# A change to a kernel

A Trainium2 kernel in raw Bass. Each change is traced through the code before it is run; then its result is given, and at the end why.

## The inputs

From the reference program:

~~~python
D_MODEL = 1024
BATCH = 1
SEQ = 256
DEPTH = 4
N_MIXERS = 3
N_A = (DEPTH + 2) // 3
N_B = (DEPTH + 1) // 3
N_C = DEPTH // 3
ATTN_GROUPS = ((128, 1), (512, 4), (2048, 16))
N_GROUPS = len(ATTN_GROUPS)
HEADS_PER_GROUP = 16
HEAD_DIM = 64
ROT_DIM = HEAD_DIM // 4
ROPE_THETA = 500000.0
QKV_WIDTH = 3 * N_GROUPS * HEADS_PER_GROUP * HEAD_DIM
ATTN_OUT_WIDTH = HEADS_PER_GROUP * HEAD_DIM
SC_WIDTH = 3
CONF_CONV_WIDTH = 31
FFN_DIM = 2816
FFN_CONV_WIDTH = 3
EPS_RMS = 1e-6
EPS_LN = 1e-5
NEG_INF = -1e30
DEPTH_2 = 1
N_META = 16
A_HEADS = 4
A_DK = 64
A_DV = 2 * A_DK
B_HEADS = 4
B_DQ = 128
B_DC = 256
B_DV = 128
IDX_HEADS = 8
IDX_DIM = 64
IDX_TOPK_MAX = 256
REL_BUCKETS = 32
REL_MAX_DIST = 128
N_BIAS_HEADS = A_HEADS + B_HEADS
D_FF = 2816
Q_BLOCK = 128
EPS = 1e-6
A_SCALE = A_DK ** -0.5
B_SCALE = B_DC ** -0.5
N_IN = sum(IN_SIZES)
IN_SPLITS = [int(v) for v in np.cumsum(IN_SIZES)[:-1]]
D_MIX = A_HEADS * A_DV + B_HEADS * B_DV
_drawn_inputs = setup_inputs
def setup_inputs(seed=0):
    out = dict(first_inputs(seed))
    for name, value in second_inputs(seed + 1).items():
        if name != "x":
            out[name + "_2"] = value
    return out
def setup_inputs(seed=0):
    import zlib
    import numpy as np
    out = dict(_drawn_inputs(seed))
    spreads = {}
    factors = {'cc_b_pw1': 7.819,
     'cc_b_dw': 3.794,
     'cc_ln_b': 7.971,
     'cc_b_pw2': 4.695,
     'rel_bias_2': 5.611,
     'ffn1_norm_2': 8.0,
     'mix_norm_2': 7.46,
     'a_q_norm_2': 8.0,
     'a_k_norm_2': 8.0,
     'a_lambda_q2_2': 26.448,
     'a_lambda_k2_2': 22.84,
     'a_subln_2': 200.0,
     'b_kv_norm_2': 8.0,
     'b_q_norm_2': 8.0,
     'ffn2_norm_2': 23.109,
     'a_lambda_q1_2': 8.0,
     'a_lambda_k1_2': 8.0}
    for name, (base, spread) in spreads.items():
        noise = np.random.default_rng([zlib.crc32(name.encode()), seed]).standard_normal(out[name].shape)
        drawn = base * np.exp(spread * noise) if base else spread * noise
        out[name] = __import__('jax').numpy.asarray(drawn.astype(out[name].dtype))
    for name, factor in factors.items():
        out[name] = (out[name] * factor).astype(out[name].dtype)
    return out
~~~

## The kernel

This version passes the check below. Parts that the changes do not touch are left out, as marked.

~~~python
import math
from contextlib import ExitStack
import numpy as np
import concourse.bass as bass
from concourse import mybir
F32 = mybir.dt.float32
F32R = mybir.dt.float32r
BF16 = mybir.dt.bfloat16
I32 = mybir.dt.int32
ALU = mybir.AluOpType
ACT = mybir.ActivationFunctionType
AX = mybir.AxisListType.X
P = 128
SEQ = 256
META = 16
TW = SEQ + META
QT = SEQ // P
D = 1024
KD = D // P
FF = 2816
KF = FF // P
# ... lines 22 to 32 left out
N_BIAS = 8
BUCKETS = 32
SKEW = 400
# ... lines 36 to 46 left out
C_IDENT, C_BLK, C_FREQ, C_SIGN, C_HOT, C_CAUSAL = 0, 128, 256, 257, 258, 258 + SKEW
C_MASK = C_CAUSAL + TW
C_END = C_MASK + 1152
def constants():
# ... lines 51 to 58 left out
    half = BUCKETS // 2
    for i in range(SKEW - 1):
        n = TW - 1 - i
        if n < 0:
            b = BUCKETS
        elif n < half:
            b = n
        else:
            large = np.float32(np.log(np.float32(n) / np.float32(half))) / np.float32(math.log(128 / half))
            b = min(half + int(np.float32(large * np.float32(half))), BUCKETS - 1)
        c[b, C_HOT + i] = 1.0
# ... lines 70 to 79 left out
TABLES = {"ffn_in": ACT.Silu, "swiglu": ACT.Silu, "cc_in": ACT.Sigmoid, "qk": ACT.Exp}
class Phase:
    def __init__(self, kind, n, kts, src, c0=META, w=SEQ, gain=0, bias=None, scale=1.0, layer=0, no=0):
        self.kind, self.n, self.kts, self.src = kind, n, kts, src
        self.spb = len(kts)
        self.c0, self.w = c0, w
        self.gain, self.bias, self.scale, self.layer, self.no = gain, bias, scale, layer, no
        self.s0, self.base, self.before, self.prev, self.nxt = 0, {}, None, None, None
def param_rows():
    return [
        ("mix_norm_pre", DEPTH * KD), ("mix_norm_post", DEPTH * KD), ("ffn_norm_pre", DEPTH * KD),
        ("ffn_norm_post", DEPTH * KD), ("ffn_w_conv", DEPTH * 3 * 2 * KF), ("sc_w_conv", 3 * KD),
# ... lines 92 to 105 left out
def build(nc, A, out, upto=99):
# ... lines 107 to 114 left out
    phases = []
# ... lines 116 to 125 left out
    for l in range(DEPTH):
        kind = l % 3
        gain = dict(gain=col["mix_norm_post"] + l * KD)
        phases.append(Phase("prenorm", 0, [], None, gain=col["mix_norm_pre"] + l * KD, c0=META, w=SEQ))
        if kind == 0:
            wq, wo = A["attn_w_qkv"][l // 3], A["attn_w_o"][l // 3]
            phases.append(Phase("qk", 12, K8, cols(wq, (0, SW), (512, 512))))
            phases.append(Phase("v", 6, K8, cols(wq, (6144, 6144 + SW), (512, 512)), no=attn_no))
            phases.append(Phase("attention", 0, [], None, no=attn_no))
            attn_no += 1
            phases.append(Phase("out", 2, K8, cols(wo, (0, SW), (512, 512)), bias=None, **gain))
        elif kind == 1:
            wi, wo = A["sc_w_in"][0], A["sc_w_out"][0]
            phases.append(Phase("sc_ch", 4, K8, cols(wi, (D, 2 * D), (SW, SW))))
            phases.append(Phase("sc_b", 2, K8, cols(wi, (0, SW), (512, 512))))
            phases.append(Phase("out", 2, K8, cols(wo, (0, SW), (512, 512)), bias=None, **gain))
        else:
            wi, wo = A["cc_w_pw1"][0], A["cc_w_pw2"][0]
            phases.append(Phase("cc_in", 4, K8, cols(wi, (D, 0), (SW, SW))))
            phases.append(Phase("cc_mid", 0, [], None))
            phases.append(Phase("out", 2, K8, cols(wo, (0, SW), (512, 512)), bias=col["cc_b_pw2"], **gain))
        phases.append(Phase("postnorm", 0, [], None, gain=None))
        phases.append(Phase("prenorm", 0, [], None, gain=col["ffn_norm_pre"] + l * KD, c0=META, w=SEQ))
        phases.append(Phase("ffn_in", 11, K8, cols(A["ffn_w_in"][l], (0, FF), (SW, SW)), layer=l))
        phases.append(Phase("out", 2, K22, ffn_out(A["ffn_w_out"][l]), bias=None,
                            gain=col["ffn_norm_post"] + l * KD))
        phases.append(Phase("postnorm", 0, [], None))
    marks = [i for i, ph in enumerate(phases) if ph.kind == "postnorm"]
    def swiglu(tag, c0, w):
        phases.append(Phase("prenorm", 0, [], None, gain=col[tag + "_norm_2"], c0=c0, w=w))
        g, u = kmajor(A[tag + "_w_gate_2"][0]), kmajor(A[tag + "_w_up_2"][0])
        phases.append(Phase("swiglu", 11, K8, lambda i, j: (g, u)[j][:, :, bass.ds(i * SW, SW)], c0=c0, w=w))
        phases.append(Phase("add", 2, K22, ffn_out(A[tag + "_w_down_2"][0]), c0=c0, w=w, scale=0.5))
    swiglu("ffn1", 0, TW)
    phases.append(Phase("prenorm", 0, [], None, gain=col["mix_norm_2"], c0=0, w=TW))
    win = kmajor(A["w_in_2"][0])
    z_cols = [0, 512, 1536, 2304]
    phases.append(Phase("z", 4, K8, lambda i, j: win[:, :, z_cols[i] + j * SW:z_cols[i] + (j + 1) * SW]))
    phases.append(Phase("ckv", 1, K8, lambda i, j: win[:, :, 2048:2304] if j == 0 else win[:, :, 2816:2888]))
    phases.append(Phase("va", 1, K8, lambda i, j: win[:, :, 1024 + j * SW:1024 + (j + 1) * SW]))
    phases.append(Phase("mix2", 0, [], None))
    phases.append(Phase("add", 2, K8, cols(A["w_out_2"][0], (0, SW), (512, 512)), c0=META, w=SEQ, scale=1.0))
    swiglu("ffn2", META, SEQ)
    if upto < 8:
        phases = phases[:marks[upto] + 1]
    elif upto < 11:
        adds = [i for i, ph in enumerate(phases) if ph.kind == "add"]
        phases = phases[:adds[upto - 8] + 1]
    s = 0
    count = dict(t=KD, da=2, db=2, mid=0, pre=0, post=0, hid=0, hh=0, h=KD, fm=2, fs=2, tap=0, ssq=2)
    previous = None
    streams = []
    for ph in phases:
        ph.s0 = s
        ph.base = dict(count)
# ... lines 181 to 186 left out
        if ph.kind == "prenorm":
            count["pre"] += 1
        if ph.kind == "postnorm":
            count["post"] += 1
            count["h"] += KD
        ph.follows = None
        ph.before = previous
        if ph.kind in ("add", "postnorm"):
# ... lines 195 to 197 left out
        if ph.kind in ("ffn_in", "swiglu"):
            count["hid"] += KF
            count["hh"] += KF
        if ph.kind == "ffn_in":
            count["fm"] += KF
            count["fs"] += KF
            count["tap"] += 2 * KF
        if ph.kind in ("attention", "sc_b", "cc_mid"):
            count["hid"] += KD
        if ph.kind in ("sc_b", "cc_mid"):
            count["hh"] += KD
        if ph.kind == "mix2":
            count["hid"] += 4
        if ph.kind == "out":
            count["ssq"] += KD
    for ph, after in zip(phases, phases[1:]):
        ph.follows, after.prior = after.kind, ph
    for prev, ph in zip(streams, streams[1:]):
        prev.nxt, ph.prev = ph, prev
    final = Phase("end", 0, [], None)
    final.base, final.before = count, previous
    n_par_loads = par_loads()
    with ExitStack() as ctx:
        def sb(name, shape, dt=F32):
            return ctx.enter_context(nc.sbuf_tensor(name, shape, dt))
        def sem(name):
            return ctx.enter_context(nc.semaphore(name))
# ... lines 225 to 228 left out
        base = nc.sbuf_base
        where = [base]
# ... lines 231 to 234 left out
        TILE = TW * 4
        R_A = region(2 * KD * TILE)
        R_M = region(2 * KD * TILE)
        R_H = region(2 * KF * TILE)
        R_Q = region(48 * SEQ * 4)
        fence = sb("fence", [P, (where[0] - base) // 4])
        def put(name, shape, offset, dt=F32):
            return nc.alloc_sbuf_tensor_at(name, shape, dt, offset=offset)
        a_hi = put("a_hi", [P, KD, TW], R_A, F32R)
        a_lo = put("a_lo", [P, KD, TW], R_A + KD * TILE, F32R)
        m_out = put("m_out", [P, KD, TW], R_M)
        work = put("work", [P, KD, TW], R_M + KD * TILE)
        hid_hi = put("hid_hi", [P, KF, TW], R_H, F32R)
        hid_lo = put("hid_lo", [P, KF, TW], R_H + KF * TILE, F32R)
        qk = put("qk", [P, 48, SEQ], R_Q)
        v_tok = [put(f"v_tok{t}", [P, 3072], R_H + t * KF * TILE + KD * TILE) for t in range(2)]
        roped = [put(f"roped{j}", [P, 6, SEQ], R_H + j * KF * TILE) for j in range(2)]
        prob = [put("prob0", [P, 384], R_A + 12 * SEQ * 4),
                put("prob1", [P, 768], R_A + 12 * SEQ * 4 + 384 * 4)]
        o_tok = put("o_tok", [P, 2, D], R_M)
        probT = [put(f"probT{j}", [P, 384], R_M + 2 * D * 4 + j * 384 * 4) for j in range(3)]
        rope_c = put("rope_c", [P, 3, SEQ], R_M + 2 * D * 4 + 3 * 384 * 4)
        rope_s = sb("rope_s", [P, 3, SEQ])
        cv = put("cv", [P, 4, SEQ], R_Q)
        sg = put("sg", [P, 2, TW], R_Q + 4 * SEQ * 4)
        hs = put("hs", [P, 2, TW], R_Q + 4 * SEQ * 4 + 2 * TILE)
        ch = put("ch", [P, 4, SEQ], R_Q + 4 * SEQ * 4 + 4 * TILE)
        y_sc = put("y_sc", [P, KD, SEQ], R_Q + 4 * SEQ * 4 + 4 * TILE + 4 * SEQ * 4)
        gpad = put("gpad", [P, KD, PAD + SEQ], R_Q + 8192)
        cacc = put("cacc", [P, KD, SEQ], R_Q + 8192 + KD * (PAD + SEQ) * 4)
        diag = put("diag", [P, len(CC_PE) * TAPS, P], R_H)
# ... lines 266 to 276 stand in the diff
        qlat = put("qlat", [P, 8, SEQ], o2)
        c_tok = put("c_tok", [P, 3, 256], o2 + 8 * SEQ * 4)
        va = put("va", [P, 3, 512], o2 + 8 * SEQ * 4 + 3072)
        uk = put("uk", [P, 4, 256], o2 + 8 * SEQ * 4 + 3072 + 6144)
        uv = put("uv", [P, 8, P], o2 + 8 * SEQ * 4 + 3072 + 6144 + 4096)
        tmp1 = put("tmp1", [P, 14, TW], R_H + KD * TILE)
        tmp2 = put("tmp2", [P, 14, TW], R_H + KF * TILE + KD * TILE)
        y_out = put("y_out", [P, 2, D], R_Q)
# ... lines 285 to 287 left out
        ones = sb("ones", [P, P])
# ... lines 289 to 306 left out
        relb = small[0:BUCKETS + 1, 32:40]
        iwq = sb("iwq", [P, 16])
        mark = sb("mark", [P, 27])
        warm = sb("warm", [P, 64])
        st2 = sb("st2", [P, 16])
        top8 = sb("top8", [P, 8])
        ps = ctx.enter_context(nc.psum_tensor("ps", [P, 8, 512], F32))
        raw_landed = [sem(f"raw_landed{j}") for j in range(2)]
# ... lines 315 to 320 stand in the diff
        start_set, chain, lam_exp, cc_silu = sem("start_set"), sem("chain"), sem("lam_exp"), sem("cc_silu")
        relw_ready, rel_done, skew_ready, skew_stored, bias_landed = (
            sem("relw_ready"), sem("rel_done"), sem("skew_ready"), sem("skew_stored"), sem("bias_landed"))
        trig_ready, lprod_ready, lam_done, lam_ready, mask_ready = (
            sem("trig_ready"), sem("lprod_ready"), sem("lam_done"), sem("lam_ready"), sem("mask_ready"))
        arg_ready = sem("arg_ready")
        sq_ready, sum_done, std_ready, rstd_ready, an_ready, ahi_ready, a_ready = (
            sem("sq_ready"), sem("sum_done"), sem("std_ready"), sem("rstd_ready"), sem("an_ready"),
            sem("ahi_ready"), sem("a_ready"))
        h_ready, mh_ready = sem("h_ready"), sem("mh_ready")
        ssq_ready, post_sum, post_std, post_rstd = (
            sem("ssq_ready"), sem("post_sum"), sem("post_std"), sem("post_rstd"))
        tap_ready, silu_ready, hid_mul, hid_hi_ready, hid_ready = (
            sem("tap_ready"), sem("silu_ready"), sem("hid_mul"), sem("hid_hi_ready"), sem("hid_ready"))
        rope_in, rope_mid, rope_t1, rope_ready = sem("rope_in"), sem("rope_mid"), sem("rope_t1"), sem("rope_ready")
        sc_done = [sem(f"scores_done{q}") for q in range(2)]
        mx_ready = [sem(f"max_ready{q}") for q in range(2)]
        ex_ready = [sem(f"exp_ready{q}") for q in range(2)]
        rv_ready = [sem(f"rinv_ready{q}") for q in range(2)]
        pt_done = [sem(f"turned{j}") for j in range(3)]
        pt_copied = [sem(f"turned_copied{j}") for j in range(3)]
        o_done = [sem(f"o_done{q}") for q in range(2)]
        o_drained = [sem(f"o_drained{q}") for q in range(2)]
        oT_done, oT_hi = sem("oT_done"), sem("oT_hi")
        out_done, out_copied, out_stored = sem("out_done"), sem("out_copied"), sem("out_stored")
        cc_sum, cc_stat, cc_mu, cc_norm = sem("cc_sum"), sem("cc_stat"), sem("cc_mu"), sem("cc_norm")
        cc_tap_pool, diag_ready, cc_product, cc_drained = (
            sem("cc_tap_pool"), sem("diag_ready"), sem("cc_product"), sem("cc_drained"))
        u_landed, tap_mid, sc_tap, cc_tap, tables_ready = (
            sem("u_landed"), sem("tap_mid"), sem("sc_tap"), sem("cc_tap"), sem("tables_ready"))
        oa_clamped, oa_sq, oa_sum, oa_var, oa_root, oa_out = (
            sem("oa_clamped"), sem("oa_sq"), sem("oa_sum"), sem("oa_var"), sem("oa_root"), sem("oa_out"))
        oa_hi, ob_hi, ob_lo = sem("oa_hi"), sem("ob_hi"), sem("ob_lo")
        iw_done, iw_ready = sem("iw_done"), sem("iw_ready")
        ql_done, ql_copied, qn_ready = sem("ql_done"), sem("ql_copied"), sem("qn_ready")
        gn_sq, gn_sum, gn_std, gn_rstd, gn_out = (
            sem("gn_sq"), sem("gn_sum"), sem("gn_std"), sem("gn_rstd"), sem("gn_out"))
        ct_done, ct_copied = sem("ct_done"), sem("ct_copied")
        ix_done, ix_relu, ix_used, sel_ready = sem("ix_done"), sem("ix_relu"), sem("ix_used"), sem("sel_ready")
        s2_done, s2_biased, s2_max, s2_exp, s2_prob = (
            sem("s2_done"), sem("s2_biased"), sem("s2_max"), sem("s2_exp"), sem("s2_prob"))
        t2_done, t2_copied, ol_done, ol_copied, o2_done, o2_copied = (
            sem("t2_done"), sem("t2_copied"), sem("ol_done"), sem("ol_copied"), sem("o2_done"), sem("o2_copied"))
        scratch = nc.dram_tensor("skew_scratch", (P, N_BIAS, SKEW), F32, kind="Internal").ap()
# ... lines 365 to 369 left out
        def slot_free(eng, ph, i, j):
# ... lines 371 to 373 left out
            if j == 1:
                eng.wait_ge(tile_done, i * 4 + ph.base["t"])
            elif j == 0 and first:
                if ph.prev.spb == 2:
                    eng.wait_ge(tile_done, ph.base["t"] - 2)
                else:
                    eng.wait_ge(mid_used, ph.base["mid"])
            elif j == 0 and ph.spb == 2:
                eng.wait_ge(tile_done, i * 4 + (ph.base["t"] - 2))
            elif j == 0:
                eng.wait_ge(mid_used, i * 4 + ph.base["mid"])
            elif j == 4:
                eng.wait_ge(tile_done, i * 4 + (ph.base["t"] + 2))
            else:
                eng.wait_ge(mid_used, i * 4 + (ph.base["mid"] + {2: 1, 3: 2, 5: 3}[j]))
        def h_wait(eng, ph, k):
            b = ph.before
            if b is None:
                eng.wait_ge(h_ready, ph.base["h"] - KD + k + 1)
            elif k % 4 < 2:
                eng.wait_ge(drained_a, b.base["da"] + 2 * (k // 4) + k % 2 + 1)
            else:
                eng.wait_ge(drained_b, b.base["db"] + 2 * (k // 4) + k % 2 + 1)
# ... lines 397 to 418 left out
        norms += [([z[:, 16, :], z[:, 17, :]], ones, 1.0 / 256, [par[:, gc:gc + 1], par[:, gc + 1:gc + 2]])]
        norms += [([qlat[:, 2 * t, :], qlat[:, 2 * t + 1, :]], ones, 1.0 / 256,
                   [par[:, gl:gl + 1], par[:, gl + 1:gl + 2]]) for t in range(4)]
        tiles_before = [sum(len(x[0]) for x in norms[:n]) for n in range(len(norms) + 1)]
        def gn_squares(act, n):
            for k, src in enumerate(norms[n][0]):
# ... lines 425 to 435 left out
        def gn_sums(pe, n):
# ... lines 437 to 440 left out
            for k, src in enumerate(srcs):
# ... lines 442 to 445 left out
        def gn_scale(dve, n):
            srcs, _, _, gains = norms[n]
            w = srcs[0].shape[-1]
            dve.wait_ge(gn_std, n + 1)
            dve.wait_ge(gn_out, tiles_before[n])
            dve.reciprocal(rstd[:, 0:w], std[:, 0:w]).then_inc(gn_rstd, 1)
            dve.wait_ge(gn_rstd, n + 1)
# ... lines 453 to 458 stand in the diff
            act.activation(warm[:, loaded[0]:loaded[0] + 1], ident[:, 0:1], func)
        def combo(c):
            return (c % 8) // 4, c % 4
        def scores_count(c):
            return 2 * (c + 1) if c < 8 else 16 + (c - 7)
        def mix2_scalar(act, B):
            act.wait_ge(drained_b, B["db"])
            act.wait_ge(drained_a, B["da"])
            for n in range(8):
                act.wait_ge(ql_done, n + 1)
                act.copy(qlat[:, n, :], ps[:, n % 4, 0:SEQ]).then_inc(ql_copied, 1)
# ... lines 470 to 477 left out
            for k, (k0, kn) in enumerate(KT):
                act.wait_ge(ct_done, k + 1)
                act.copy(c_tok[0:kn, k, :], ps[0:kn, k, 0:256]).then_inc(ct_copied, 1)
# ... lines 481 to 495 left out
            def high_b(c):
                q, head = combo(c)
                act.wait_ge(o2_done, c + 1)
                act.copy(hid_hi[:, 4 + head, q * P:(q + 1) * P], ps[:, 5, 0:P]).then_inc(ob_hi, 1)
            exps(0)
            exps(1)
            for c in range(16):
# ... lines 503 to 508 left out
                act.copy(p2T[0:META, 0, :], ps[0:META, 6, 0:P])
                act.copy(p2T[:, 1:2 + q, :], ps[:, 6, P:(2 + q) * P].rearrange("p (k t) -> p k t", t=P)
# ... lines 511 to 515 left out
                if c < 8:
                    act.wait_ge(o2_done, c + 1)
                    act.copy(o_a[:, head, q * P:(q + 1) * P], ps[:, 5, 0:P]).then_inc(o2_copied, 1)
                else:
                    act.wait_ge(ol_done, c - 7)
                    act.wait_ge(o2_done, c)
                    act.copy(olT, ps[:, 7, 0:2 * P].rearrange("p (c t) -> p c t", c=2)).then_inc(ol_copied, 1)
# ... lines 523 to 530 left out
            for t in range(4):
                act.wait_ge(oa_out, t + 1)
                act.copy(hid_hi[:, t, 0:SEQ], o_a[:, t, :]).then_inc(oa_hi, 1)
# ... lines 534 to 633 left out
        def mix2_tensor(pe, B):
# ... lines 635 to 646 left out
            for k, (k0, kn) in enumerate(KT):
# ... lines 648 to 676 left out
            def turn(c):
# ... lines 678 to 680 left out
                for k, (k0, kn) in enumerate(KT[:2 + q]):
                    mm = pe.transpose(ps[0:kn, 6, k * P:(k + 1) * P], p2[c % 2][:, k0:k0 + kn], ident[:])
                mm.then_inc(t2_done, 1)
            def values(c):
# ... lines 685 to 687 left out
                if c < 8:
                    pe.wait_ge(o2_copied, c)
                    for k, (_, kn) in enumerate(kts):
# ... lines 691 to 695 left out
                for f in range(2):
                    for k, (_, kn) in enumerate(kts):
# ... lines 698 to 710 left out
            for c in range(16):
# ... lines 712 to 717 left out
                if 8 <= c < 12:
                    pe.wait_ge(oa_sq, c - 7)
                    pe.wait_ge(oa_var, c - 8)
                    pe.matmul(ps[:, 4, 0:SEQ], ones[:], work[:, c - 8, 0:SEQ], start=True, stop=True
                              ).then_inc(oa_sum, 1)
            project(15)
        def load_params(eng, share, landed):
            row, n = 0, 0
            for name, rows in param_rows():
                src = A[name]
# ... lines 728 to 747 left out
        def _(sp):
            xv = A["x"][0].rearrange("(t p) d -> p t d", p=P)
            sp.dma_start(ident[:], A["const"][:, C_IDENT:C_IDENT + P]).then_inc(ident_landed, 16)
            sp.dma_start(x_stage[:], xv).then_inc(x_landed, 16)
            sp.dma_start(m_stage[:], A["meta_tokens_2"]).then_inc(x_landed, 16)
            cst = A["const"]
# ... lines 754 to 760 stand in the diff
            load_params(sp, 0, par_landed)
            sp.wait_ge(start_set, 1)
            sp.dma_start(relb[0:BUCKETS, :], A["rel_bias_2"]).then_inc(rel_landed, 16)
            for ph in phases:
                if not ph.n:
                    continue
                if ph.kind == "ckv":
                    sp.wait_ge(skew_stored, 16)
                    sp.wait_ge(tile_done, ph.prior.base["t"])
                    skew = bass.AP(scratch.tensor, P - 1, [[N_BIAS * SKEW - 1, P], [SKEW, N_BIAS], [1, TW]])
                    sp.dma_start(m_out[:], skew).then_inc(bias_landed, 16)
# ... lines 772 to 777 stand in the diff
                        sp.wait_ge(lo_ready, i * ph.spb + (ph.s0 + j - 1))
                    sp.dma_start(slab_view(raw, ph, j), src).then_inc(raw_landed[j % 2], 16)
                if ph.kind in ("z", "cc_in"):
                    for i in range(ph.n):
                        for j in range(ph.spb):
                            load(i, j)
# ... lines 784 to 789 left out
                if ph.n > lo + 1:
                    with sp.Fori(lo, ph.n) as i:
# ... lines 792 to 794 left out
                    for j in range(ph.spb):
                        load(lo, j)
            sp.wait_ge(out_copied, 4)
            sp.dma_start(out[0].rearrange("(t p) d -> p t d", p=P), y_out[:]).then_inc(out_stored, 16)
            sp.wait_ge(out_stored, 16)
        @block.scalar
# ... lines 801 to 807 stand in the diff
                act.wait_ge(par_turned, j + 1)
                w = min(512, n_par - 512 * j)
                act.copy(par[:, 512 * j:512 * j + w], ps[:, 4 + j, 0:w]).then_inc(par_ready, 1)
            act.wait_ge(arg_ready, 2)
            act.activation(trig[4][:], trig[2][:], ACT.Sin).then_inc(trig_ready, 1)
            act.activation(trig[5][:], trig[3][:], ACT.Sin).then_inc(trig_ready, 1)
            act.wait_ge(lam_done, 1)
            act.activation(lexp, ps[:, 5, 0:2], ACT.Exp).then_inc(lam_exp, 1)
            def split_hi(ph, i, j):
                act.wait_ge(raw_landed[j % 2], (i * (ph.spb // 2) + (ph.s0 // 2 + j // 2 + 1)) * 16)
                slot_free(act, ph, i, j)
                act.copy(slab_view(w_hi, ph, j), slab_view(raw, ph, j)).then_inc(hi_ready, 1)
            def split_ahead(ph, i, is_last):
                if not is_last:
                    split_hi(ph, i + 1, 0)
                elif ph.nxt is not None:
                    split_hi(ph.nxt, 0, 0)
            split_hi(streams[0], 0, 0)
            for ph in phases:
                B = ph.base
                if ph.kind == "prenorm":
# ... lines 829 to 831 left out
                        act.activation(work[:, k, 0:w], h[:, k, c0:c0 + w], ACT.Square).then_inc(sq_ready, 1)
                    act.wait_ge(sum_done, n + 1)
                    act.activation(std[:, 0:w], ps[:, 4, 0:w], ACT.Sqrt, bias=eps_rms, scale=1.0 / D
                                   ).then_inc(std_ready, 1)
                    if ph.follows in TABLES:
                        load_table(act, TABLES[ph.follows])
# ... lines 838 to 854 stand in the diff
                        for j in range(4):
                            if j == 2:
                                split_ahead(ph, i, is_last)
                            act.wait_ge(tile_done, i * 4 + (B["t"] + j + 1))
                            if ph.kind == "qk":
                                o = qk[:, bass.ds(i * 4 + j, 1), :].rearrange("p a t -> p (a t)")
# ... lines 861 to 867 left out
                            act.copy(o, src).then_inc(drained_a if j < 2 else drained_b, 1)
                    bodies(act, ph.n, body)
                elif ph.kind == "attention":
                    a0 = HEADS * ph.no + 1
# ... lines 872 to 887 left out
                    def copy_turned(j, n):
                        act.wait_ge(pt_done[j], n + (a0 + 1))
                        act.wait_ge(o_done[min(j, 1)], n + a0)
                        act.copy(probT[j][:], ps[:, 3 + j, 0:384]).then_inc(pt_copied[j], 1)
# ... lines 892 to 908 left out
                    for k in range(KD):
                        act.wait_ge(oT_done, KD * ph.no + k + 1)
                        act.copy(hid_hi[:, k, 0:SEQ], ps[:, 4 + k % 4, 0:SEQ]).then_inc(oT_hi, 1)
                elif ph.kind == "out":
                    load_table(act, ACT.Sqrt)
                    def drain(i, j):
# ... lines 915 to 919 left out
                        if ph.bias is None:
# ... lines 921 to 955 left out
                elif ph.kind == "ffn_in":
                    taps = col["ffn_w_conv"] + ph.layer * 3 * 2 * KF
                    def first_tap(i, j):
# ... lines 959 to 963 left out
                        g = par[:, bass.ds(i * 2 + (taps + 2 * 2 * KF + (j % 2) + (j // 2) * KF), 1)]
# ... lines 965 to 997 left out
                elif ph.kind == "sc_b":
                    def body(i, is_last):
                        split_hi(ph, i, 1)
                        for j in range(4):
# ... lines 1002 to 1005 left out
                            act.copy(hid_hi[:, i * 4 + j, 0:SEQ], work[:, i * 4 + j, 0:SEQ]).then_inc(hid_hi_ready, 1)
                    for i in range(ph.n):
                        body(i, i == ph.n - 1)
                elif ph.kind == "cc_mid":
                    for t, k in enumerate(CC_PE):
# ... lines 1011 to 1015 left out
                    for t, k in enumerate(CC_PE):
# ... lines 1017 to 1020 left out
                    act.activation(std[:, 0:SEQ], ps[:, 4, 0:SEQ], ACT.Copy, scale=1.0 / D).then_inc(cc_mu, 1)
# ... lines 1022 to 1025 left out
                    act.activation(std[:, 0:SEQ], ps[:, 5, 0:SEQ], ACT.Sqrt, bias=eps_ln, scale=1.0 / D
                                   ).then_inc(cc_mu, 1)
                    load_table(act, ACT.Silu)
                    for k in range(KD):
# ... lines 1030 to 1034 left out
                        act.copy(hid_hi[:, k, 0:SEQ], work[:, k, 0:SEQ]).then_inc(hid_hi_ready, 1)
                elif ph.kind == "ckv":
# ... lines 1037 to 1040 left out
                    for j in range(2):
                        act.wait_ge(tile_done, B["t"] + j + 1)
                        act.copy(z[:, 16 + j, :], ps[:, j, 0:TW]).then_inc(drained_a, 1)
# ... lines 1044 to 1048 left out
                    act.copy(z[0:HD, 18, :], ps[0:HD, 2, 0:TW])
                    act.copy(z[HD:P, 18, :], ps[0:HD, 2, 0:TW]).then_inc(drained_b, 1)
# ... lines 1051 to 1056 left out
                elif ph.kind == "va":
                    split_hi(ph, 0, 1)
                    for j in range(4):
# ... lines 1060 to 1063 left out
                        if j % 2 == 0:
                            act.copy(va[:, 1, c:c + SW], ps[:, j, 0:SW]).then_inc(drained_a if j < 2 else drained_b, 1)
                        else:
                            act.copy(va[:, 2, c:c + SW], ps[:, j, 0:SW])
                            act.copy(va[0:META, 0, c:c + SW], ps[0:META, j, SW:2 * SW]
# ... lines 1069 to 1074 left out
            for t in range(4):
                act.wait_ge(out_done, t + 1)
                act.copy(y_out[:, t // 2, (t % 2) * 512:(t % 2 + 1) * 512], ps[:, 4 + t, :]).then_inc(out_copied, 1)
        @block.vector
        def _(dve):
# ... lines 1080 to 1084 left out
            dve.memset(relb, NEG).then_inc(start_set, 1)
# ... lines 1086 to 1088 left out
            dve.memset(ones[:], 1.0).then_inc(start_set, 1)
            for k, s in enumerate(sc_done + mx_ready + ex_ready + rv_ready + pt_done + pt_copied + o_done
                                  + o_drained + [rope_in, rope_mid, rope_t1, rope_ready]):
                dve.memset(mark[:, 4 + k:5 + k], 0.0).then_inc(s, 1)
            dve.memset(mark[:, 0:1], 0.0).then_inc(drained_a, 2)
            dve.memset(mark[:, 1:2], 0.0).then_inc(drained_b, 2)
            dve.memset(mark[:, 2:3], 0.0).then_inc(ssq_ready, 2)
            dve.memset(mark[:, 3:4], 0.0).then_inc(hid_mul, 2)
            dve.memset(mark[:, 26:27], 0.0).then_inc(silu_ready, 2)
            for k in range(KD):
# ... lines 1099 to 1105 stand in the diff
            link(dve.tensor_scalar(trig[0][:], trig[1][:], 1.0 / TWO_PI, ROUND, ALU.mult, ALU.add))
            link(dve.tensor_scalar(trig[0][:], trig[0][:], ROUND, None, ALU.subtract))
            for part in (PI_A, PI_B, PI_C):
                link(dve.scalar_tensor_tensor(out=trig[1][:], in0=trig[0][:], scalar=-part, in1=trig[1][:],
                                              op0=ALU.mult, op1=ALU.add))
            edge = 3.1415925
            link(dve.tensor_scalar(trig[3][:], trig[1][:], math.pi / 2, None, ALU.add))
            link(dve.tensor_scalar(trig[0][:], trig[3][:], math.pi, -TWO_PI, ALU.is_gt, ALU.mult))
            link(dve.tensor_tensor(trig[3][:], trig[3][:], trig[0][:], ALU.add))
            dve.tensor_scalar(trig[2][:], trig[1][:], edge, -edge, ALU.min, ALU.max).then_inc(arg_ready, 1)
# ... lines 1116 to 1125 stand in the diff
            dve.tensor_copy(trc[:, 1, :], trig[5][:])
            dve.tensor_scalar(trc[:, 0, :], trig[5][:], 0.125, None, ALU.mult).then_inc(tables_ready, 1)
            dve.wait_ge(par_ready, 2)
            g0, b0 = col["mix_norm_post"] + 2 * KD, col["cc_b_pw2"]
            dve.tensor_tensor(bgain, par[:, g0:g0 + KD], par[:, b0:b0 + KD], ALU.mult)
            dve.tensor_scalar(sub08, par[:, col["a_subln_2"]:col["a_subln_2"] + 1], (1.0 - LAM_INIT) * OA_SCALE, None, ALU.mult)
# ... lines 1132 to 1139 left out
            def split_ahead(ph, i, is_last):
                if not is_last:
                    split_lo(ph, i + 1, 0)
                elif ph.nxt is not None:
                    split_lo(ph.nxt, 0, 0)
            def rope(no, p, part):
                n = p * 2 + part
                r0 = HEADS * no + 1
                src = qk[:].rearrange("p (a g e) t -> p a g e t", a=2, g=3)[:, part, :, bass.ds(p, 1), :
# ... lines 1149 to 1157 left out
            for ph in phases:
                B = ph.base
                if ph.kind == "prenorm":
# ... lines 1161 to 1168 left out
                elif ph.kind == "postnorm":
# ... lines 1170 to 1175 left out
                elif ph.kind == "v":
                    def body(i, is_last):
                        if is_last:
                            dve.wait_ge(drained_a, B["da"])
                            dve.wait_ge(drained_b, B["db"])
                            rope(ph.no, 0, 0)
                        split_lo(ph, i, 1)
                        if is_last:
                            rope(ph.no, 0, 1)
                        split_ahead(ph, i, is_last)
                    bodies(dve, ph.n, body)
                elif ph.kind in ("ckv", "va"):
                    first = 0 if ph.kind == "ckv" else 4
                    split_lo(ph, 0, 1)
                    gn_scale(dve, first)
                    split_ahead(ph, 0, True)
# ... lines 1192 to 1197 stand in the diff
                        split_ahead(ph, i, is_last)
                    bodies(dve, ph.n, body)
                elif ph.kind == "add":
                    w = ph.w
                    def add(i, j):
                        dve.wait_ge(tile_done, i * 4 + (B["t"] + j + 1))
# ... lines 1204 to 1220 left out
                elif ph.kind == "attention":
                    a0 = HEADS * ph.no + 1
# ... lines 1223 to 1237 left out
                    rope(ph.no, 1, 0)
                    def body(i, is_last):
                        for m in range(4):
# ... lines 1241 to 1246 left out
                            if not (is_last and m >= 1):
                                rope(ph.no, i * 2 + (m + 3) // 2, (m + 3) % 2)
# ... lines 1249 to 1251 left out
                    for k in range(KD):
                        dve.wait_ge(oT_hi, KD * ph.no + k + 1)
                        dve.tensor_tensor(hid_lo[:, k, 0:SEQ], ps[:, 4 + k % 4, 0:SEQ], hid_hi[:, k, 0:SEQ].bitcast(F32),
                                          ALU.subtract).then_inc(hid_ready, 1)
                elif ph.kind == "ffn_in":
                    taps = col["ffn_w_conv"] + ph.layer * 3 * 2 * KF
                    def tap(i, j, back):
                        g = par[:, bass.ds(i * 2 + (taps + (2 - back) * 2 * KF + (j % 2) + (j // 2) * KF), 1)]
# ... lines 1260 to 1274 left out
                elif ph.kind in ("swiglu", "cc_in"):
# ... lines 1276 to 1278 left out
                    def body(i, is_last):
# ... lines 1280 to 1282 left out
                        for j in range(2):
                            dve.wait_ge(tile_done, i * 4 + (B["t"] + 3 + j))
                            if ph.kind == "swiglu":
                                dve.wait_ge(hid_ready, i * 2 + (B["hid"] + j - 1))
# ... lines 1287 to 1331 left out
                elif ph.kind == "cc_mid":
# ... lines 1333 to 1338 left out
                    with dve.Fori(0, TAPS - 1) as j:
                        for c, k in enumerate(CC_DVE):
# ... lines 1341 to 1354 left out
        def _(pool):
            load_params(pool, 2, par_landed_pool)
            for ph in phases:
                B = ph.base
                if ph.kind == "prenorm":
# ... lines 1360 to 1364 left out
                elif ph.kind == "postnorm":
# ... lines 1366 to 1380 left out
                elif ph.kind in ("ffn_in", "swiglu"):
                    w = ph.w
                    def body(i, is_last):
                        for j in range(2):
# ... lines 1385 to 1396 left out
                            pool.tensor_tensor(lo, hs[:, j, 0:w], hi.bitcast(F32), ALU.subtract).then_inc(hid_ready, 1)
                    bodies(pool, ph.n, body)
                elif ph.kind == "cc_in":
# ... lines 1400 to 1403 left out
                    for j in range(TAPS):
                        g = [par[:, w0 + j * KD + k:w0 + j * KD + k + 1] for k in CC_POOL]
                        if j == 0:
                            for c, k in enumerate(CC_POOL):
# ... lines 1408 to 1411 left out
                        for c, k in enumerate(CC_POOL):
# ... lines 1413 to 1417 left out
                        for c, k in enumerate(CC_POOL):
# ... lines 1419 to 1422 left out
                elif ph.kind in ("sc_b", "cc_mid"):
                    for k in range(KD):
                        pool.wait_ge(hid_hi_ready, B["hh"] + k + 1)
                        pool.tensor_tensor(hid_lo[:, k, 0:SEQ], work[:, k, 0:SEQ], hid_hi[:, k, 0:SEQ].bitcast(F32),
                                           ALU.subtract).then_inc(hid_ready, 1)
                elif ph.kind == "attention":
                    r0 = HEADS * ph.no + 1
                    def rope(p, slot, part):
                        n = p * 2 + part
                        src = qk[:].rearrange("p (a g e) t -> p a g e t", a=2, g=3)[:, part, :, bass.ds(p, 1), :
# ... lines 1433 to 1441 left out
                    pool.wait_ge(drained_a, ph.prior.base["da"])
                    pool.wait_ge(drained_b, ph.prior.base["db"])
# ... lines 1444 to 1451 left out
                    a0 = HEADS * ph.no + 1
                    bodies(pool, 4, body)
                elif ph.kind == "mix2":
                    for t in range(4):
                        pool.wait_ge(oa_hi, t + 1)
                        pool.tensor_tensor(hid_lo[:, t, 0:SEQ], o_a[:, t, :], hid_hi[:, t, 0:SEQ].bitcast(F32),
                                           ALU.subtract).then_inc(hid_ready, 1)
        @block.tensor
        def _(pe):
# ... lines 1461 to 1479 left out
            pe.matmul(ps[:, 5, 0:2], ones[0:HD, :], lprod, start=True, stop=True).then_inc(lam_done, 1)
# ... lines 1481 to 1484 left out
            def bank_free(ph, i, j):
                if j < 2:
                    pe.wait_ge(drained_a, i * 2 + (ph.base["da"] + j - 1))
                else:
                    pe.wait_ge(drained_b, i * 2 + (ph.base["db"] + j - 3))
            def slab_split(ph, i, j):
                pe.wait_ge(lo_ready, i * ph.spb + (ph.s0 + j + 1))
            for ph in phases:
                B = ph.base
                if ph.kind == "prenorm":
                    n, w = B["pre"], ph.w
                    for k in range(KD):
# ... lines 1497 to 1505 stand in the diff
                        for j in range(4):
                            if j % 2 == 0:
                                slab_split(ph, i, j // 2)
                            bank_free(ph, i, j)
                            c = slice((j % 2) * P, (j % 2 + 1) * P)
                            for k in range(KD):
                                if j == 0:
                                    pe.wait_ge(a_ready, KD * (B["pre"] - 1) + k + 1)
                                mm = mm3(ps[:, j, 0:w], w_hi[j // 2][:, k, c], w_lo[j // 2][:, k, c],
                                         a_hi[:, k, 0:w], a_lo[:, k, 0:w], k == 0, k == KD - 1)
                            mm.then_inc(tile_done, 1)
# ... lines 1517 to 1530 stand in the diff
                                slab_split(ph, i, j // 2)
                            bank_free(ph, i, j)
                            c = slice((j % 2) * P, (j % 2 + 1) * P)
                            for k in range(KD):
                                mm = mm3(ps[:, j, 0:SW], a_hi[:, k, c], a_lo[:, k, c],
                                         w_hi[j // 2][:, k, :], w_lo[j // 2][:, k, :], k == 0, k == KD - 1)
                            mm.then_inc(tile_done, 1)
                elif ph.kind in ("out", "add"):
                    if ph.kind == "add" and ph.spb == 2:
                        pe.wait_ge(hid_ready, B["hid"])
                        pe.wait_ge(ob_lo, 8)
                    w = ph.w
                    if ph.spb == 2:
                        with pe.Fori(0, ph.n) as i:
                            for j in range(4):
# ... lines 1546 to 1549 left out
                                for k in range(KD):
                                    if j == 0 and ph.kind == "out":
                                        pe.wait_ge(hid_ready, B["hid"] - KD + k + 1)
# ... lines 1553 to 1555 left out
                    else:
                        with pe.Fori(0, ph.n) as i:
                            for pair in range(2):
                                k0 = 0
                                for part in range(3):
# ... lines 1561 to 1563 left out
                                    for t in range(2):
# ... lines 1565 to 1568 left out
                                        for k in range(kn):
                                            if j == 0:
                                                pe.wait_ge(hid_ready, B["hid"] - KF + k0 + k + 1)
                                            mm = mm3(ps[:, j, 0:w], w_hi[s % 2][:, k, c], w_lo[s % 2][:, k, c],
                                                     hid_hi[:, k0 + k, 0:w], hid_lo[:, k0 + k, 0:w],
                                                     k0 + k == 0, k0 + k == KF - 1)
# ... lines 1575 to 1611 left out
                elif ph.kind == "attention":
                    a0 = HEADS * ph.no + 1
                    def scores(q, n, slot, half):
# ... lines 1615 to 1618 left out
                        for g, (bank, c) in enumerate(outs):
# ... lines 1620 to 1634 left out
                    def values(j, n, head):
# ... lines 1636 to 1639 left out
                        for b in range(3):
                            blk = b + (3 if j == 2 else 0)
                            g, kt = (blk, 0) if q == 0 else (blk // 2, blk % 2)
                            mm = pe.matmul(ps[:, 6 + q, 0:HD], probT[j][:, b * P:(b + 1) * P],
                                           v_tok[kt][:, bass.ds(head * HD + g * D, HD)],
# ... lines 1645 to 1672 left out
                    for k in range(KD):
                        if k >= 4:
                            pe.wait_ge(hid_ready, B["hid"] + k - 3)
# ... lines 1676 to 1678 left out
                elif ph.kind == "cc_mid":
                    pe.wait_ge(drained_b, B["db"])
                    for t, k in enumerate(CC_PE):
# ... lines 1682 to 1689 left out
                    for k in range(KD):
                        mm = pe.matmul(ps[:, 4, 0:SEQ], ones[:], cacc[:, k, :], start=(k == 0), stop=(k == KD - 1))
                    mm.then_inc(cc_sum, 1)
                    for k in range(KD):
                        pe.wait_ge(cc_norm, k + 1)
                        mm = pe.matmul(ps[:, 5, 0:SEQ], ones[:], work[:, k, 0:SEQ], start=(k == 0), stop=(k == KD - 1))
# ... lines 1696 to 1712 left out
def kernel(**inputs):
# ... lines 1714 to 1718 left out
    for name in _INS + ["const"]:
        a = constants() if name == "const" else _np.ascontiguousarray(inputs[name])
        arrays[f"in_{name}_dram"] = a
        args[name] = nc.dram_tensor(f"in_{name}_dram", a.shape, mybir.dt.from_np(a.dtype), kind="ExternalInput").ap()
    out = nc.dram_tensor("out_0_dram", (1, SEQ, D), F32, kind="ExternalOutput").ap()
# ... lines 1724 to 1726 left out
~~~

## The check

Each version is built for the chip and then run in the instruction-level simulator with its race detector on. The run must end, and the outputs must be finite and agree with the reference within bounds. A version can fail by a data race, a semaphore race, a deadlock, NaN or inf, wrong values, a read of memory that it has not written, or a refusal by the build. The simulator fills memory that was never written with NaN and refuses most reads of bytes that still belong to an earlier tile.

## Change 1, to the kernel above

~~~diff
--- before.py
+++ after.py
@@ -266,11 +266,11 @@
         p_stage = put("p_stage", [P, 8, P], R_M)
         x_stage = put("x_stage", [P, 2, D], R_Q)
         m_stage = put("m_stage", [META, D], R_Q + 8 * D)
-        skew_stage = put("skew_stage", [P, N_BIAS, SKEW], R_H + KF * TILE + KD * TILE)
+        skew_stage = put("skew_stage", [P, N_BIAS, SKEW], R_Q + 26 * D)
         trig = [put(f"trig{j}", [P, SEQ], R_Q + 25 * D + j * D) for j in range(6)]
         pos_i = put("pos_i", [P, SEQ], R_Q + 32 * D, I32)
-        hot = put("hot", [BUCKETS + 1, SKEW], R_H + KD * TILE)
-        relw = put("relw", [BUCKETS + 1, N_BIAS, P], R_H + KD * TILE + SKEW * 4)
+        hot = put("hot", [BUCKETS + 1, SKEW], R_Q + 39 * D)
+        relw = put("relw", [BUCKETS + 1, N_BIAS, P], R_Q + 41 * D)
         mask_f = put("mask_f", [P, 1152], R_Q + 40 * D)
         z = put("z", [P, 20, TW], R_Q)
         o2 = R_Q + 20 * TILE
@@ -315,6 +315,7 @@
         hi_ready, lo_ready, mid_used = sem("hi_ready"), sem("lo_ready"), sem("mid_used")
         tile_done, drained_a, drained_b = sem("tile_done"), sem("drained_a"), sem("drained_b")
         x_landed, ident_landed, const_landed = sem("x_landed"), sem("ident_landed"), sem("const_landed")
+        hot_landed = sem("hot_landed")
         par_landed, par_landed_pool = sem("par_landed"), sem("par_landed_pool")
         pos_landed, lam_landed, rel_landed = sem("pos_landed"), sem("lam_landed"), sem("rel_landed")
         consts_cast, par_turned, par_ready = sem("consts_cast"), sem("par_turned"), sem("par_ready")
@@ -453,6 +454,28 @@
             for src, g in zip(srcs, gains):
                 dve.scalar_tensor_tensor(out=src, in0=src, scalar=g, in1=rstd[:, 0:w], op0=ALU.mult,
                                          op1=ALU.mult).then_inc(gn_out, 1)
+        attn = [n for n, ph in enumerate(phases) if ph.kind == "attention"][0]
+        rel_phase = phases[attn + 1]
+        last_qk = [ph for ph in phases if ph.kind == "qk"][-1]
+        gaps = [ph for ph in phases[attn:] if ph.kind in ("prenorm", "postnorm")][:3]
+        rel_heads = [(0, 1, 2), (3, 4, 5), (6, 7)]
+        def rel_sums(pe, ph):
+            if ph in gaps:
+                pe.wait_ge(relw_ready, 1)
+                pe.wait_ge(hot_landed, 16)
+                for k in rel_heads[gaps.index(ph)]:
+                    if k >= 3:
+                        pe.wait_ge(skew_ready, k - 2)
+                    pe.matmul(ps[:, 5 + k % 3, 0:SKEW - 1], relw[:, k, :], hot[:, 0:SKEW - 1],
+                              start=True, stop=True).then_inc(rel_done, 1)
+        def rel_copies(act, ph):
+            if ph in gaps:
+                for k in rel_heads[gaps.index(ph)]:
+                    act.wait_ge(rel_done, k + 1)
+                    act.copy(skew_stage[:, k, 0:SKEW - 1], ps[:, 5 + k % 3, 0:SKEW - 1]).then_inc(skew_ready, 1)
+                if ph is gaps[-1]:
+                    act.wait_ge(skew_ready, N_BIAS)
+                    act.dma_start(scratch[:, :, 0:SKEW - 1], skew_stage[:, :, 0:SKEW - 1]).then_inc(skew_stored, 16)
         loaded = [0]
         def load_table(act, func):
             loaded[0] += 1
@@ -754,7 +777,6 @@
             sp.dma_start(blk64[:], cst[:, C_BLK:C_BLK + P]).then_inc(const_landed, 16)
             sp.dma_start(freq, cst[:, C_FREQ:C_FREQ + 2]).then_inc(const_landed, 16)
             sp.dma_start(mask_f[:], cst[:, C_MASK:C_MASK + 1152]).then_inc(const_landed, 16)
-            sp.dma_start(hot[:, 0:SKEW - 1], cst[0:BUCKETS + 1, C_HOT:C_HOT + SKEW - 1]).then_inc(const_landed, 16)
             sp.dma_start(pos_i[:], A["positions"].to_broadcast([P, SEQ])).then_inc(pos_landed, 16)
             for k, name in enumerate(("a_lambda_q1_2", "a_lambda_q2_2", "a_lambda_k1_2", "a_lambda_k2_2")):
                 sp.dma_start(lvec[:, k:k + 1], A[name].rearrange("a d -> d a")).then_inc(lam_landed, 16)
@@ -772,6 +794,10 @@
                     sp.dma_start(tmp2[:, 0, :], A["const"][:, C_CAUSAL:C_CAUSAL + TW]).then_inc(bias_landed, 16)
                     sp.dma_start(uk[:], A["b_w_uk_2"][0].rearrange("h d c -> d h c")).then_inc(u_landed, 16)
                     sp.dma_start(uv[:], A["b_w_uv_2"][0].rearrange("h (c p) d -> p (h c) d", p=P)).then_inc(u_landed, 16)
+                if ph.prev is rel_phase:
+                    sp.wait_ge(hid_ready, rel_phase.base["hid"])
+                    sp.dma_start(hot[:, 0:SKEW - 1], A["const"][0:BUCKETS + 1, C_HOT:C_HOT + SKEW - 1]
+                                 ).then_inc(hot_landed, 16)
                 def load(i, j, first=False):
                     src = ph.src(i, j)
                     if not first:
@@ -801,7 +827,7 @@
         def _(act):
             load_params(act, 1, par_landed)
             act.wait_ge(ident_landed, 16)
-            act.wait_ge(const_landed, 64)
+            act.wait_ge(const_landed, 48)
             act.copy(identb[:], ident[:]).then_inc(consts_cast, 1)
             act.copy(maskb[:], mask_f[:]).then_inc(consts_cast, 1)
             for j in range(2):
@@ -838,17 +864,14 @@
                     for k in range(KD):
                         act.wait_ge(an_ready, KD * n + k + 1)
                         act.copy(a_hi[:, k, 0:w], work[:, k, 0:w]).then_inc(ahi_ready, 1)
+                    rel_copies(act, ph)
                 elif ph.kind == "postnorm":
                     act.wait_ge(post_sum, B["post"] + 1)
                     act.activation(std[:, 0:SEQ], ps[:, 4, 0:SEQ], ACT.Sqrt, bias=eps_rms, scale=1.0 / D
                                    ).then_inc(post_std, 1)
+                    rel_copies(act, ph)
                 elif ph.kind in ("qk", "v", "z"):
-                    if ph.kind == "v" and ph.no == 0:
-                        for k in range(N_BIAS):
-                            act.wait_ge(rel_done, k + 1)
-                            act.copy(skew_stage[:, k, 0:SKEW - 1], ps[:, 6 + k % 2, 0:SKEW - 1]).then_inc(skew_ready, 1)
-                        act.wait_ge(skew_ready, N_BIAS)
-                        act.dma_start(scratch[:, :, 0:SKEW - 1], skew_stage[:, :, 0:SKEW - 1]).then_inc(skew_stored, 16)
+                    if ph is last_qk:
                         act.wait_ge(skew_stored, 16)
                     def body(i, is_last):
                         split_hi(ph, i, 1)
@@ -1099,7 +1122,7 @@
                 dve.wait_ge(tile_done, k + 1)
                 dve.tensor_copy(h[:, k, :], ps[:, k % 4, 0:TW]).then_inc(h_ready, 1)
             dve.wait_ge(ident_landed, 16)
-            dve.wait_ge(const_landed, 64)
+            dve.wait_ge(const_landed, 48)
             dve.wait_ge(pos_landed, 16)
             link(dve.tensor_copy(trig[0][:], pos_i[:]))
             link(dve.tensor_scalar(trig[1][:], trig[0][:], freq[:, 0:1], None, ALU.mult))
@@ -1116,10 +1139,6 @@
             dve.tensor_scalar(trig[3][:], trig[3][:], edge, -edge, ALU.min, ALU.max).then_inc(arg_ready, 1)
             dve.wait_ge(lam_landed, 64)
             dve.tensor_tensor(lprod, lvec[:, 0:2], lvec[:, 2:4], ALU.mult).then_inc(lprod_ready, 1)
-            dve.wait_ge(rel_landed, 16)
-            for k in range(N_BIAS):
-                last_rel = dve.tensor_scalar(relw[:, k, :], ones[0:BUCKETS + 1, :], relb[:, k:k + 1], None, ALU.mult)
-            last_rel.then_inc(relw_ready, 1)
             dve.wait_ge(trig_ready, 2)
             link(dve.tensor_scalar(trs[:, 1, :], trig[4][:], freq[:, 1:2], None, ALU.mult))
             dve.tensor_scalar(trs[:, 0, :], trs[:, 1, :], 0.125, None, ALU.mult)
@@ -1192,6 +1211,12 @@
                     for n in range(first + 1, first + 4):
                         gn_scale(dve, n)
                 elif ph.kind in ("qk", "z", "out"):
+                    if ph is rel_phase:
+                        dve.wait_ge(hid_ready, B["hid"])
+                        dve.wait_ge(rel_landed, 16)
+                        for k in range(N_BIAS):
+                            op = dve.tensor_scalar(relw[:, k, :], ones[0:BUCKETS + 1, :], relb[:, k:k + 1], None, ALU.mult)
+                        op.then_inc(relw_ready, 1)
                     def body(i, is_last):
                         for j in range(1, ph.spb):
                             split_lo(ph, i, j)
@@ -1497,9 +1522,11 @@
                         pe.wait_ge(sq_ready, KD * n + k + 1)
                         mm = pe.matmul(ps[:, 4, 0:w], ones[:], work[:, k, 0:w], start=(k == 0), stop=(k == KD - 1))
                     mm.then_inc(sum_done, 1)
+                    rel_sums(pe, ph)
                 elif ph.kind == "postnorm":
                     pe.wait_ge(ssq_ready, B["ssq"])
                     pe.matmul(ps[:, 4, 0:SEQ], ones[:], ssq[:, 0:SEQ], start=True, stop=True).then_inc(post_sum, 1)
+                    rel_sums(pe, ph)
                 elif ph.kind in ("qk", "sc_ch", "sc_b", "cc_in", "ffn_in", "swiglu", "z"):
                     w = TW if ph.kind == "z" else ph.w
                     def body(i):
@@ -1517,14 +1544,6 @@
                     with pe.Fori(0, ph.n) as i:
                         body(i)
                 elif ph.kind == "v":
-                    if ph.no == 0:
-                        pe.wait_ge(relw_ready, 1)
-                        pe.wait_ge(const_landed, 64)
-                        for k in range(N_BIAS):
-                            if k >= 2:
-                                pe.wait_ge(skew_ready, k - 1)
-                            pe.matmul(ps[:, 6 + k % 2, 0:SKEW - 1], relw[:, k, :], hot[:, 0:SKEW - 1],
-                                      start=True, stop=True).then_inc(rel_done, 1)
                     with pe.Fori(0, ph.n) as i:
                         for j in range(4):
                             if j % 2 == 0:
~~~

### Trace

**1. Hunks in order.**
- Buffers: `skew_stage`, `hot` and `relw` move from R_H to R_Q at 26D, 39D and 41D, with D = 1024 bytes.
- Semaphore `hot_landed` is added.
- `rel_phase`, `last_qk`, `gaps`, `rel_heads`, `rel_sums` and `rel_copies` are added. They use PSUM banks 5, 6, 7 and semaphores `relw_ready`, `hot_landed`, `rel_done`, `skew_ready`, `skew_stored`.
- SP: the `hot` load leaves the start (const_landed total 64 to 48) and is reissued before the stream whose `prev` is `rel_phase`.
- ACT: its const wait becomes 48; `rel_copies` follow prenorm and postnorm; the block in `v` goes; the `skew_stored` wait sits at `last_qk`.
- DVE: const wait 48; the `relw` build moves to the start of `rel_phase`.
- PE: `rel_sums` follow prenorm and postnorm; the block in `v`, with its waits on relw_ready and const_landed, goes.

**2. Which phases.** Layer 0 (kind 0) runs prenorm, qk, v, attention, out, postnorm, prenorm, ffn_in, out, postnorm. So `rel_phase` is the attention `out`. `gaps` is the mixer postnorm, the ffn prenorm and the ffn postnorm of layer 0, with heads (0,1,2), (3,4,5), (6,7). Layers 0 and 3 have qk, so `last_qk` is in layer 3. `Phase` defines no equality, so `ph in gaps` is by identity.

**3. Bytes.** R_Q holds 49152.
- skew_stage: 26624 + 8·400·4 = 39424.
- hot: 39936 + 1600 = 41536.
- relw: 41984 + 4096 = 46080.

The three are disjoint and inside the region. `mask_f` (40960 to 45568) overlaps hot and relw, and `trig`/`pos_i` overlap skew_stage. Those are startup data, and qk of layer 0 already overwrites all of R_Q.

**4. Does another buffer live there between layer 0's out and layer 3's qk?**
- cv ends at 4096, sg at 6272, hs at 8448, ch at 12544, y_sc at 20736.
- gpad starts at 8192. A 31-tap causal convolution gives PAD = 30, so gpad takes 8·286·4 = 9152 and ends at 17344. cacc ends at 25536, under 26624. PAD's own line is left out, but trig's old place at 25600 agrees.

Nothing printed reaches 26624 in layers 1 and 2. `z`, `o2` and the latent buffers come after layer 3.

**5. Are the old qk readers finished when hot and relw are written?** DVE runs `dve.wait_ge(hid_ready, B["hid"])`. PE's own wait in out, `B["hid"] - KD + k + 1`, reaches B["hid"] at k = 7, so this is the full attention count. Each attention increment follows `oT_hi`, which follows `oT_done` on PE. The oT transposes need every head's output, hence every score and every rope feeding one. The inner waits are partly left out, but that chain is the dataflow itself. SP makes the same wait on `rel_phase.base["hid"]` before loading hot. The order closes for both writers.

**6. Can SP reach the hot load before PE needs it?** The stream after out is ffn_in, so `ph.prev is rel_phase` is true there. SP first issues out's four slabs, which need only `lo_ready` of earlier slabs, all of which complete before or while out runs. It then waits for hid_ready, already needed by out's first column. PE waits on hot_landed first in the postnorm after out. ffn_in's first slab is delayed slightly; ACT and DVE want it only in `split_ahead` at the end of out, when attention is over. No cycle forms.

**7. Does DVE's added wait block itself?** The awaited increments are its own attention subtractions, earlier in its stream. `rel_landed` is raised by an SP load issued before any phase. Nothing in attention needs relw, so no cycle forms here either.

**8. Is relb still intact?** It is `small[0:BUCKETS + 1, 32:40]`, memset to NEG with rows 0..31 loaded. It is now read after setup has written `bgain`, `sub08` and the like. The lines that place those names are left out. No printed line writes columns 32:40 again, so this remains open, without evidence of a clash.

**9. PSUM banks, run by hand.** k = 0,1,2 use banks 5,6,7 in the first gap.
- Earlier users are the oT tiles in `ps[:, 4 + k % 4]`, read by ACT and DVE. relw_ready comes after DVE's wait on the full hid_ready, and every DVE subtraction waits for oT_hi, so both readers are done.
- k = 3 reuses bank 5 and waits skew_ready ≥ 1, the copy of k = 0. k = 4 waits 2 and k = 5 waits 3.
- k = 6 (bank 5) waits 4, the copy of k = 3. k = 7 (bank 6) waits 5, the copy of k = 4.

Each wait names exactly the copy that last read that bank. The Trainium skill's PSUM page makes simultaneous access by two engines to one bank and quadrant an error, so neighbours matter. The norm sums use bank 4, and out and ffn_in use banks 0 to 3. None meets 5 to 7 during the gaps.

**10. Could ACT and PE wait on each other inside a gap?** First postnorm: PE issues post_sum then the three products; ACT does its Sqrt then waits rel_done 1, 2, 3. Prenorm: PE issues sum_done, then k = 3..5, whose skew_ready waits (1, 2, 3) were met in the previous phase. ACT finishes its a_hi copies, which depend on the sum already issued, then copies 4, 5, 6. Last postnorm: k = 6, 7 need 4 and 5, met. PE never waits there on a copy ACT makes later than PE's own product.

**11. The store.** After the eighth copy ACT does `act.wait_ge(skew_ready, N_BIAS)` and only then issues the DMA, so all staged columns 0..398 are written. That wait also puts later ACT signals after the bank reads, which covers the later use of bank 5 by cc_mid. The next overwriter of skew_stage is ACT's copy into qk in layer 3, preceded by `act.wait_ge(skew_stored, 16)`. hot and relw are overwritten there too; ACT had waited rel_done 8, so the PE reads are over. ckv's reader still waits skew_stored 16.

**12. Waits removed.** Three const_landed loads remain: blk64, freq, mask_f. They give 48, so waits of 48 mean all have landed. PE lost its direct const wait. Its later use of blk64 comes after gn_sq from ACT, which passed const_landed 48. An unseen wait of 64 would hang, but none is printed. The old removed `skew_stored` wait in v protected R_H, which the stage no longer uses.

**13. Legality.** relw [33,128] and hot [33,399] start at partition 0, the output is 399 fp32 in one bank, and the operand forms equal the earlier ones. One more semaphore stays under the 256 on the core that the Trainium skill's overview gives, of which some are reserved.

**14. Weighing.** No fault is established. The riskiest new access is skew_stage in R_Q while its store is in flight across layers 1 and 2. It is closed by cacc ending at 25536 and by the skew_stored wait at `last_qk`. The hidden layout of `small` is the residual doubt. The forecast is that the version should pass.

Verdict before the run: it passes the check (chance of passing: 84 in 100).

### Result

The version passed the check.

## Why change 1 passed

A near version deadlocked:

~~~text
DeadlockException: Deadlock detected!
simulate(): machine quiescent with 7 timeline(s) still parked — deadlock:
  Core 0: DVE waits for ACT, ACT waits for SP, SP waits for PL, PL waits for DVE.
  The program has branches, so an instruction said to be still to come may never run.
  Core 0: DVE is stuck at I-4320 (TensorTensor, kernel.py:1157): hi_ready (Sem102) is 36 and must be >= 37. ACT I-1190 (TensorCopy, kernel.py:845) would add 1, but comes 1 instruction after I-1189, where ACT is stuck; 143 more instructions would add to it.
[cut]
~~~

From that version to this one:

~~~diff
--- before.py
+++ after.py
@@ -795,6 +795,6 @@
                     sp.dma_start(uk[:], A["b_w_uk_2"][0].rearrange("h d c -> d h c")).then_inc(u_landed, 16)
                     sp.dma_start(uv[:], A["b_w_uv_2"][0].rearrange("h (c p) d -> p (h c) d", p=P)).then_inc(u_landed, 16)
-                if ph is rel_phase:
-                    sp.wait_ge(hid_ready, ph.base["hid"])
+                if ph.prev is rel_phase:
+                    sp.wait_ge(hid_ready, rel_phase.base["hid"])
                     sp.dma_start(hot[:, 0:SKEW - 1], A["const"][0:BUCKETS + 1, C_HOT:C_HOT + SKEW - 1]
                                  ).then_inc(hot_landed, 16)
~~~

The riskiest placement is SP's new wait for attention to finish, because the next stream's first slab is split at the end of the current stream. At the end of `v`, `split_ahead` runs `split_hi(ph.nxt, 0, 0)` and `split_lo(ph.nxt, 0, 0)`: ACT and DVE already need the first slab of `out`, before attention. `if ph.prev is rel_phase:` keeps SP free to issue all of `out`'s slabs first and to wait only ahead of `ffn_in`'s. `ffn_in`'s first slab is wanted at the end of `out`, when `hid_ready` has its full attention count.

The near version had `if ph is rel_phase:`, so SP stopped before `out`'s own slabs. The message gives `hi_ready` at 36 with 37 needed: `qk` has 12·2 slabs and `v` 6·2, together 36, so slab 37 is `out`'s first. DVE waited for ACT, ACT for SP's load (likely on `raw_landed`), and SP for `hid_ready`, which attention raises only after DVE passes that split. The message routes SP to DVE through PL; the semaphores behind those two edges are not printed.

The rule comes from the code: an in-order issuing engine must not wait for a phase that needs a load still behind it in its queue.

The trace in hindsight. The forecast was right. Step 6 decided it: it placed the `hot` load behind `out`'s four slabs and set the need for `ffn_in`'s first slab at `split_ahead` at the end of `out`. It did not spell out that `v` splits `out`'s first slab early, which is what the near version tripped on.

Step 9 omits attention's `ps[:, 6 + q, 0:HD]` products as earlier users of banks 6 and 7.

Steps 4, 5, 8 and 12 leaned on left-out lines: PAD, attention's inner waits, the layout of `small`, and the path to `blk64`. The pass settles these for the simulator only; a run on a chip is not run.

To carry over. When a wait for a phase's result is added to the queue that loads weight slabs, list which slabs that phase and those before it split ahead, and check that every one is issued before the wait.
